# A change to a kernel

A Trainium2 kernel in raw Bass. Each change is traced through the code before it is run; then its result is given, and at the end why.

## The inputs

From the reference program:

~~~python
D_MODEL = 1024
BATCH = 1
SEQ = 1024
DEPTH = 1
CHUNK = 64
HEAD_DIM = 64
D_MIX = D_MODEL
ROPE_THETA = 10000.0
NORM_EPS = 1e-6
SUBLN_EPS = 1e-5
NEG_INF = -1e30
SWA_WIDTH = D_MIX // 2
SWA_HEADS = SWA_WIDTH // HEAD_DIM
SWA_KV_HEADS = 2
SWA_GROUP = SWA_HEADS // SWA_KV_HEADS
SWA_WINDOW = 128
SWA_WINDOW_CHUNKS = SWA_WINDOW // CHUNK
DIFF_WIDTH = D_MIX - SWA_WIDTH
DIFF_HEADS = DIFF_WIDTH // (2 * HEAD_DIM)
Q_BLOCK = 128
Q_A = SWA_HEADS * HEAD_DIM
K_A = SWA_KV_HEADS * HEAD_DIM
V_A = SWA_KV_HEADS * HEAD_DIM
G_A = SWA_WIDTH
Q_B = DIFF_HEADS * 2 * HEAD_DIM
K_B = DIFF_HEADS * 2 * HEAD_DIM
V_B = DIFF_HEADS * 2 * HEAD_DIM
G_B = DIFF_WIDTH
IN_COLS = [Q_A, K_A, V_A, G_A, Q_B, K_B, V_B, G_B]
SPLITS = [int(v) for v in np.cumsum(IN_COLS)[:-1]]
D_IN = int(sum(IN_COLS))
kernel_name = "hymba_swa_sink_diffattn_gated_trunk"
_drawn_inputs = setup_inputs
def setup_inputs(seed: int = 0) -> dict:
    key = jax.random.key(seed)
    ks = jax.random.split(key, 12)
    f32 = jnp.float32
    x = jax.random.normal(ks[0], (BATCH, SEQ, D_MODEL), f32)
    norm_w = 1.0 + 0.02 * jax.random.normal(ks[1], (DEPTH, D_MODEL), f32)
    w_in = jax.random.normal(ks[2], (DEPTH, D_MODEL, D_IN), f32) * D_MODEL ** -0.5
    sinks = 0.5 * jax.random.normal(ks[3], (DEPTH, SWA_HEADS), f32)
    lambda_q1 = 0.1 * jax.random.normal(ks[4], (DEPTH, HEAD_DIM), f32)
    lambda_k1 = 0.1 * jax.random.normal(ks[5], (DEPTH, HEAD_DIM), f32)
    lambda_q2 = 0.1 * jax.random.normal(ks[6], (DEPTH, HEAD_DIM), f32)
    lambda_k2 = 0.1 * jax.random.normal(ks[7], (DEPTH, HEAD_DIM), f32)
    subln_w = 1.0 + 0.02 * jax.random.normal(ks[8], (DEPTH, 2 * HEAD_DIM), f32)
    w_o = jax.random.normal(ks[9], (DEPTH, D_MIX, D_MODEL), f32) * D_MIX ** -0.5
    final_norm_w = 1.0 + 0.02 * jax.random.normal(ks[10], (D_MODEL,), f32)
    return {"x": x, "norm_w": norm_w, "w_in": w_in, "sinks": sinks,
            "lambda_q1": lambda_q1, "lambda_k1": lambda_k1,
            "lambda_q2": lambda_q2, "lambda_k2": lambda_k2,
            "subln_w": subln_w, "w_o": w_o, "final_norm_w": final_norm_w}
def setup_inputs(seed=0):
    import zlib
    import numpy as np
    out = dict(_drawn_inputs(seed))
    spreads = {}
    factors = {'norm_w': 3.843,
     'sinks': 64.0,
     'lambda_k1': 5.688,
     'lambda_q2': 6.038,
     'subln_w': 25.096,
     'final_norm_w': 8.493}
    for name, (base, spread) in spreads.items():
        noise = np.random.default_rng([zlib.crc32(name.encode()), seed]).standard_normal(out[name].shape)
        drawn = base * np.exp(spread * noise) if base else spread * noise
        out[name] = __import__('jax').numpy.asarray(drawn.astype(out[name].dtype))
    for name, factor in factors.items():
        out[name] = (out[name] * factor).astype(out[name].dtype)
    return out
~~~

## The kernel

This version passes the check below.

~~~python
from contextlib import ExitStack
import numpy as np
import concourse.bass as bass
from concourse import mybir
F32 = mybir.dt.float32
F32R = mybir.dt.float32r
ALU = mybir.AluOpType
ACT = mybir.ActivationFunctionType
AX_X = mybir.AxisListType.X
P = 128
S = 1024
D = 1024
HD = 64
KD = D // P
NS = S // P
HALF = 512
NEG = -1e30
CHUNK = 64
NB = 4
SCALE = HD ** -0.5
LAMBDA_INIT = 0.8 - 0.6
NORM_EPS = 1e-6
SUBLN_EPS = 1e-5
QA, KA, VA, GA, QB, KB, VB, GB = 0, 512, 640, 768, 1280, 1792, 2304, 2816
def weight_tiles():
    tiles = [("kb", 0), ("qb", 0), ("vb", 0)]
    for h, beside in zip(range(1, NB), (("va", 0), ("gb", 0), ("gb", 1))):
        tiles += [("kb", h), ("vb", h), ("qb", h), beside]
    tiles += [("qa", t) for t in range(4)] + [("ka", 0), ("gb", 2), ("gb", 3)] + [("ga", t) for t in range(4)]
    return tiles
TILES = weight_tiles()
NT = len(TILES)
STACKED = ("qb", "kb")
PROLOGUE = 4
WA = NB * NS
COLUMNS = {"qa": QA, "ka": KA, "va": VA, "ga": GA, "qb": QB, "kb": KB, "vb": VB, "gb": GB}
def make_plan():
    plan, waiting = [], []
    def project(half, a=0, b=3 * KD):
        plan.append(("proj", half, a, b))
    def after(half):
        plan.append(("copy", half))
        if half[1] == 1 and half[0] + 2 < NT:
            plan.append(("split", half[0] + 2))
        settle()
        waiting.append(half)
    def settle():
        for half in waiting:
            plan.append(("place", half))
            if TILES[half[0]][0] in STACKED:
                plan.append(("stack", half))
        waiting.clear()
    plan += [("xsquare", s) for s in range(3)] + [("xnorm", 0), ("split", 0)]
    for s in range(NS):
        plan += [("xsquare", s + 3)] if s + 3 < NS else []
        plan += [("xnorm", s + 1)] if s + 1 < NS else []
        plan += [("xturn", s)]
        plan += [("split", 1)] if s == 2 else []
        if s >= 3:
            half, a = [((0, 0), 0), ((0, 0), 12), ((1, 0), 0), ((1, 0), 12), ((0, 1), 0)][s - 3]
            project(half, a, 12 + a if s < NS - 1 else 24)
            if s != 3 and s != 5:
                after(half)
    plan += [("lambda",)]
    for half in ((1, 1), (2, 0), (2, 1)):
        project(half)
        after(half)
        if half == (2, 0):
            plan += [("scores", 0, 0), ("scores", 0, 1)]
    plan += [("softmax", 0)]
    fills = []
    for h in range(1, NB):
        n = 3 + 4 * (h - 1)
        fills += [[x] for x in ((n, 0), (n, 1), (n + 1, 0), (n + 1, 1), (n + 2, 0), (n + 3, 0), (n + 2, 1), (n + 3, 1))]
    n = 3 + 4 * (NB - 1)
    fills += [[(n + t, 0), (n + t, 1)] for t in range(4)]
    fills += [[(t, h)] for t in range(n + 4, NT) for h in range(2)]
    steps = WA + 2 * NS
    fills += [[] for _ in range(steps - len(fills))]
    windowed_gates = 0
    for w in range(steps):
        fill = fills[w]
        if fill:
            project(fill[0], 0, 12 if len(fill) == 1 else 24)
        if w + 1 < steps:
            plan += [("scores", w + 1, m) for m in range(2) if w + 1 < WA or m == (w + 1) % 2]
        if len(fill) == 2:
            after(fill[0])
        plan += [("turns", w)]
        if fill:
            project(fill[-1], 12 if len(fill) == 1 else 0, 24)
        if w + 1 < steps:
            plan += [("softmax", w + 1)]
        if fill:
            after(fill[-1])
        else:
            settle()
        plan += [("values", w)]
        if not fill and w >= WA:
            done = sum(st[0] == "split" for st in plan)
            plan += [("split", n) for n in range(done, min(done + 2, NT + KD))]
            ready = (w - WA + 1) // 2
            plan += [("gate", i) for i in range(windowed_gates, min(windowed_gates + 2, ready))]
            windowed_gates = min(windowed_gates + 2, ready)
    settle()
    plan += [("gate", i) for i in range(windowed_gates, NS)]
    done = sum(st[0] == "split" for st in plan)
    plan += [("split", n) for n in range(done, NT + KD)]
    plan += [("msplit", 0), ("msplit", 1)]
    for i in range(NS):
        plan += [("out", i), ("result", i)]
        plan += [("msplit", i + 2)] if i + 2 < NS else []
    return plan
PLAN = make_plan()
def build(nc, x, norm_w, w_in, sinks, lq1, lk1, lq2, lk2, subln_w, w_o, final_w, cos_t, sin_t, out):
    x_rows = x.rearrange("b (i p) d -> p (b i) d", p=P)
    out_rows = out.rearrange("b (i p) d -> p (b i) d", p=P)
    w_cols = w_in.rearrange("l (k p) c -> p (l k) c", p=P)
    with ExitStack() as ctx:
        def keep(name, shape, dt=F32):
            return ctx.enter_context(nc.sbuf_tensor(name, shape, dt))
        ident = keep("ident", [P, P])
        w_raw = keep("w_raw", [P, 2, KD, P])
        w_hi = keep("w_hi", [P, 2, KD, P], F32R)
        w_lo = keep("w_lo", [P, 2, KD, P], F32R)
        o_b = keep("o_b", [P, NB, NS, P])
        raw = keep("raw", [P, 2, HALF])
        swp = keep("swp", [P, 2, HALF])
        o_sq = keep("o_sq", [P, 4, P])
        minus_half = keep("minus_half", [P, 8])
        ss = keep("ss", [P, 6, 8])
        ms = keep("ms", [P, 6, 8])
        rstd = keep("rstd", [P, 6, 8])
        lam_in = keep("lam_in", [P, 4, HD])
        lam_s = keep("lam_s", [P, 8])
        lam_junk = keep("lam_junk", [P, 2, HD])
        neg_lam = keep("neg_lam", [P, 1])
        sub_w = keep("sub_w", [P, 1])
        sub_ws = keep("sub_ws", [P, 1])
        sink = keep("sink", [P, 8])
        neg_sink = keep("neg_sink", [P, 8])
        nmax = keep("nmax", [P, 2, 4])
        rsum = keep("rsum", [P, 2, 4])
        rinv = keep("rinv", [P, 2, 4])
        esink = keep("esink", [P, 2, 4])
        with ExitStack() as early:
            def first(name, shape, dt=F32):
                return early.enter_context(nc.sbuf_tensor(name, shape, dt))
            kb = first("kb", [P, 2, 2, S], F32R)
            qb = first("qb", [P, 2, 2, S], F32R)
            vb = first("vb", [P, 2, NS, P])
            qa = first("qa", [P, 4, S])
            va = first("va", [P, NS, P])
            pr = first("pr", [P, 2, S])
            at = first("at", [P, 2, S])
            aT = first("aT", [P, 2, HALF])
            cos = first("cos", [P, S])
            sin = first("sin", [P, S])
            xT_hi = first("xT_hi", [P, KD, S], F32R)
            xT_lo = first("xT_lo", [P, KD, S], F32R)
        with ExitStack() as tail:
            def last_of(name, shape, dt=F32):
                return tail.enter_context(nc.sbuf_tensor(name, shape, dt))
            ka = last_of("ka", [P, 2, S])
            mixA = last_of("mixA", [P, 4, S])
            gA = last_of("gA", [P, 4, S])
            mix_hi = last_of("mix_hi", [P, 2, KD, P], F32R)
            mix_lo = last_of("mix_lo", [P, 2, KD, P], F32R)
            x_again = last_of("x_again", [P, 2, D])
            y = last_of("y", [P, 2, D])
            res = last_of("res", [P, 2, D])
            fin_w = last_of("fin_w", [P, D])
            unused = last_of("unused", [P, D])
            wo_hi = last_of("wo_hi", [P, KD, D], F32R)
            wo_lo = last_of("wo_lo", [P, KD, D], F32R)
        x_in = o_b[:].rearrange("p h i e -> p (h i e)").rearrange("p (b d) -> p b d", d=D)
        mixB = o_b[:].rearrange("p h i e -> p h (i e)")
        norm_row = at[:, 1, :]
        at_a = at[:].rearrange("p b (h k) -> p b h k", h=4)
        pr_a = pr[:].rearrange("p b (h k) -> p b h k", h=4)
        def psum(name, shape):
            return ctx.enter_context(nc.psum_tensor(name, shape, F32))
        pS = psum("pS", [P, 2, 1024])
        pT = psum("pT", [P, 2, HALF])
        pO = psum("pO", [P, HALF])
        pP = psum("pP", [P, HALF])
        pS_a = pS[:].rearrange("p b (h k) -> p b h k", h=4)
        def sem(name):
            return ctx.enter_context(nc.semaphore(name))
        const_in = sem("const_in")
        norm_in = sem("norm_in")
        table_in = sem("table_in")
        x_in_s = [sem(f"x_in{b}") for b in range(4)]
        const_ok = sem("const_ok")
        lam_dot = sem("lam_dot")
        lam_exp = sem("lam_exp")
        x_ss = sem("x_ss")
        x_rstd = sem("x_rstd")
        x_norm = sem("x_norm")
        turn_ok = sem("turn_ok")
        turn_act = sem("turn_act")
        turn_dve = sem("turn_dve")
        xhi_ok = sem("xhi_ok")
        w_in_s = [sem(f"w_in{b}") for b in range(2)]
        w_hi_ok = sem("w_hi_ok")
        w_lo_ok = sem("w_lo_ok")
        proj_ok = sem("proj_ok")
        copy_ok = sem("copy_ok")
        gate_ok = sem("gate_ok")
        swap_s = [sem(f"swap{b}") for b in range(2)]
        rope_mul = sem("rope_mul")
        rope_ok = sem("rope_ok")
        stack_hi = sem("stack_hi")
        stack_lo = sem("stack_lo")
        stack_s = [sem(f"stack{b}") for b in range(2)]
        ka_zero = sem("ka_zero")
        scores_ok = [sem(f"scores_ok{m}") for m in range(2)]
        max_ok = [sem(f"max_ok{m}") for m in range(2)]
        exp_ok = [sem(f"exp_ok{m}") for m in range(2)]
        esink_ok = sem("esink_ok")
        at_ok = sem("at_ok")
        av_ok = sem("av_ok")
        o_copied = sem("o_copied")
        o_ss = sem("o_ss")
        o_rstd = sem("o_rstd")
        o_norm = sem("o_norm")
        mixa_ok = sem("mixa_ok")
        mhi_ok = sem("mhi_ok")
        mlo_ok = sem("mlo_ok")
        out_ok = sem("out_ok")
        y_ok = sem("y_ok")
        y_ss = sem("y_ss")
        y_rstd = sem("y_rstd")
        res_ok = sem("res_ok")
        x_again_s = [sem(f"x_again{b}") for b in range(2)]
        fin_in = sem("fin_in")
        stored = [sem(f"stored{b}") for b in range(2)]
        dve_chain = sem("dve_chain")
        pool_chain = sem("pool_chain")
        projs = [st[1] for st in PLAN if st[0] == "copy"]
        kind_of = [TILES[t][0] for t, _ in projs]
        number = {ph: n for n, ph in enumerate(projs)}
        n_attention = max(n for n, ph in enumerate(projs) if PLAN.index(("copy", ph)) < PLAN.index(("values", WA + 2 * NS - 1)))
        def count(n, kinds):
            return sum(k in kinds for k in kind_of[:n])
        ROTARY, VALUE, GATE = ("qa", "ka", "qb", "kb"), ("va", "vb"), ("ga", "gb")
        def bank_no(n):
            return n % 4 if n < PROLOGUE or n > n_attention else 4
        def bank(n):
            b = bank_no(n)
            return pP[:, :] if b == 4 else pS[:, b // 2, (b % 2) * HALF:(b % 2 + 1) * HALF]
        turns = []
        for st in PLAN:
            if st[0] == "xturn":
                turns += [("x", st[1], r) for r in range(2)]
            if st[0] == "place" and TILES[st[1][0]][0] in VALUE:
                turns.append(("v", st[1]))
            if st[0] == "place" and TILES[st[1][0]][0] == "gb":
                turns.append(("o", st[1]))
            if st[0] == "turns":
                w = st[1]
                n_turns = (w % NS + 4) // 4 if w < WA else (1 if w < WA + 2 else 2)
                turns += [("a", w, r) for r in range(n_turns)]
        turn_no = {t: n for n, t in enumerate(turns)}
        att_turns = [t for t in turns if t[0] == "a"]
        att_no = {t: n for n, t in enumerate(att_turns)}
        def turns_of(w):
            return [t for t in att_turns if t[1] == w]
        def turns_read(n, kinds):
            return sum(t[0] in kinds for t in turns[:n + 1])
        def wait_bank_free(pe, n):
            earlier = [j for j in range(n) if bank_no(j) == bank_no(n)]
            if earlier:
                pe.wait_ge(copy_ok, earlier[-1] + 1)
                if kind_of[earlier[-1]] in GATE:
                    pe.wait_ge(gate_ok, count(earlier[-1] + 1, GATE))
            if n > n_attention:
                pe.wait_ge(exp_ok[bank_no(n) // 2], WA + NS)
        def wait_stage_free(eng, n):
            if n < 2:
                return
            if kind_of[n - 2] == "gb":
                eng.wait_ge(turn_dve, turns_read(turn_no[("o", projs[n - 2])], ("x", "o")))
            elif kind_of[n - 2] == "ga":
                eng.wait_ge(gate_ok, count(n - 1, GATE))
            elif kind_of[n - 2] in VALUE:
                eng.wait_ge(turn_ok, turn_no[("v", projs[n - 2])] + 1)
            elif kind_of[n - 2] in STACKED:
                eng.wait_ge(stack_s[n % 2], stacked(n - 2))
            else:
                eng.wait_ge(rope_ok, count(n - 1, ROTARY))
        def swaps(n):
            return 64 * sum(kind_of[j] in ROTARY for j in range(n % 2, n + 1, 2))
        def stacked(n):
            return 16 * sum({"kb": 4, "qb": 8}.get(kind_of[j], 0) for j in range(n % 2, n + 1, 2))
        def tile_done(kind, j, half=1):
            return number[(TILES.index((kind, j)), half)] + 1
        def o_visit(w):
            return w // 4 if w < WA else NS + w - WA
        def visit(w):
            return w if w < WA else WA + (w - WA) // 2
        def o_stat(stat, v):
            return stat[:, 2 + v // 2, 4 * (v % 2):4 * (v % 2) + 4]
        def columns_a(i):
            return (P, P) if i == 0 else (CHUNK, P + CHUNK)
        block = ctx.enter_context(nc.Block())
        @block.sync
        def _(sp):
            def load_w(n):
                if n >= NT + KD:
                    return
                if n >= 2:
                    sp.wait_ge(w_hi_ok, n - 1)
                    sp.wait_ge(w_lo_ok, n - 1)
                b = n % 2
                if n >= NT:
                    e = n - NT
                    dst = w_raw[:, b].rearrange("p k c -> p (k c)")
                    for g in range(2):
                        r = g * 4 * HD + e * HD if e < 4 else e * P + g * HD
                        sp.dma_start(dst[g * HD:(g + 1) * HD], w_o[0, r:r + HD, :]).then_inc(w_in_s[b], 16)
                    return
                kind, j = TILES[n]
                for g in range(2):
                    if kind in ("qa", "ga"):
                        c = COLUMNS[kind] + g * 4 * HD + j * HD
                        sp.dma_start(w_raw[:, b, :, g * HD:(g + 1) * HD], w_cols[:, :, c:c + HD]).then_inc(w_in_s[b], 16)
                    else:
                        c = COLUMNS[kind] + j * P
                        k = slice(g * KD // 2, (g + 1) * KD // 2)
                        sp.dma_start(w_raw[:, b, k, :], w_cols[:, k, c:c + P]).then_inc(w_in_s[b], 16)
            sp.dma_start(x_in[:, 0, :], x_rows[:, 0, :]).then_inc(x_in_s[0], 16)
            sp.dma_start(norm_row, norm_w[0:1, :].broadcast_to([P, D])).then_inc(norm_in, 16)
            for b in range(1, 4):
                sp.dma_start(x_in[:, b, :], x_rows[:, b, :]).then_inc(x_in_s[b], 16)
            load_w(0)
            load_w(1)
            for dst, src in ((lam_in[:, 0], lq1[0:1, :].broadcast_to([P, HD])),
                             (lam_in[:, 1], lk1[0:1, :].broadcast_to([P, HD])),
                             (lam_in[:, 2], lq2[0:1, :].broadcast_to([P, HD])),
                             (lam_in[:, 3], lk2[0:1, :].broadcast_to([P, HD])),
                             (sub_w[:], subln_w.rearrange("l e -> e l")),
                             (sink[:], sinks[0:1, :].broadcast_to([P, 8]))):
                sp.dma_start(dst, src).then_inc(const_in, 16)
            sp.dma_start(cos[:], cos_t).then_inc(table_in, 16)
            sp.dma_start(sin[:], sin_t).then_inc(table_in, 16)
            for st in PLAN:
                if st[0] == "xturn" and st[1] + 4 < NS:
                    s = st[1] + 4
                    sp.wait_ge(turn_ok, 2 * st[1] + 2)
                    sp.dma_start(x_in[:, s % 4, :], x_rows[:, s, :]).then_inc(x_in_s[s % 4], 16)
                if st[0] == "split":
                    load_w(st[1] + 2)
                if st[0] == "copy" and TILES[st[1][0]][0] in ROTARY:
                    n = number[st[1]]
                    sp.wait_ge(copy_ok, n + 1)
                    for q in range(4):
                        to, fr = 32 * q, 32 * (q ^ 1)
                        sp.dma_start(swp[to:to + 32, n % 2, :], raw[fr:fr + 32, n % 2, :]).then_inc(swap_s[n % 2], 16)
                if st[0] == "stack":
                    (t, half), n = st[1], number[st[1]]
                    kind, j = TILES[t]
                    frames = slice(half * HALF, (half + 1) * HALF)
                    low, high = slice(0, HD), slice(HD, P)
                    hi, lo = swp[:, n % 2, :], raw[:, n % 2, :]
                    sp.wait_ge(stack_lo, count(n + 1, STACKED))
                    if kind == "kb":
                        if j >= 2:
                            for m in range(2):
                                sp.wait_ge(scores_ok[m], NS * (j - 1))
                        k = kb[:, j % 2].bitcast(F32)
                        copies = [(k[low, 0, frames], hi[low]), (k[high, 0, frames], lo[low]),
                                  (k[low, 1, frames], lo[high]), (k[high, 1, frames], hi[high])]
                    else:
                        if j >= 1:
                            for m in range(2):
                                sp.wait_ge(scores_ok[m], NS * (j - 1) + 4 * (half + 1))
                        q = qb[:].bitcast(F32)
                        copies = [(q[low, 0, 0, frames], hi[low]), (q[low, 1, 0, frames], lo[low]),
                                  (q[high, 0, 0, frames], lo[low]), (q[high, 1, 0, frames], hi[low]),
                                  (q[low, 0, 1, frames], lo[high]), (q[low, 1, 1, frames], hi[high]),
                                  (q[high, 0, 1, frames], hi[high]), (q[high, 1, 1, frames], lo[high])]
                    for dst, src in copies:
                        sp.dma_start(dst, src).then_inc(stack_s[n % 2], 16)
                if st == ("msplit", 0):
                    sp.wait_ge(rope_ok, count(len(projs), ROTARY))
                    sp.dma_start(fin_w[:], final_w.rearrange("(o d) -> o d", o=1).broadcast_to([P, D])).then_inc(fin_in, 16)
                    sp.wait_ge(av_ok, len(att_turns))
                    for b in range(2):
                        sp.dma_start(x_again[:, b, :], x_rows[:, b, :]).then_inc(x_again_s[b], 16)
                if st[0] == "result":
                    i = st[1]
                    sp.wait_ge(res_ok, i + 1)
                    sp.dma_start(out_rows[:, i, :], res[:, i % 2, :]).then_inc(stored[i % 2], 16)
                    if i + 2 < NS:
                        sp.dma_start(x_again[:, i % 2, :], x_rows[:, i + 2, :]).then_inc(x_again_s[i % 2], 16)
            for b in range(2):
                sp.wait_ge(stored[b], 16 * NS // 2)
        @block.tensor
        def _(pe):
            def turn(t, blocks):
                n = turn_no[t]
                if n >= 2 and turns[n - 2][0] in ("x", "o"):
                    pe.wait_ge(turn_dve, turns_read(n - 2, ("x", "o")))
                elif n >= 2:
                    pe.wait_ge(turn_act, turns_read(n - 2, ("a", "v")))
                for k, src in enumerate(blocks):
                    tr = pe.transpose(pT[:, n % 2, k * P:(k + 1) * P], src, ident[:])
                tr.then_inc(turn_ok, 1)
            pe.wait_ge(const_ok, 1)
            for st in PLAN:
                if st[0] == "xturn":
                    s = st[1]
                    pe.wait_ge(x_norm, s + 1)
                    for r in range(2):
                        turn(("x", s, r), [x_in[:, s % 4, (4 * r + k) * P:(4 * r + k + 1) * P] for k in range(4)])
                if st[0] == "proj":
                    (t, half), a, b = st[1:]
                    n = number[st[1]]
                    if a == 0:
                        if half == 0:
                            pe.wait_ge(w_hi_ok, t + 1)
                            pe.wait_ge(w_lo_ok, t + 1)
                        if t == 0:
                            pe.wait_ge(turn_dve, NS * (half + 1))
                        wait_bank_free(pe, n)
                    frames = slice(half * HALF, (half + 1) * HALF)
                    for q in range(a, b):
                        k, part = q // 3, q % 3
                        w = (w_hi, w_hi, w_lo)[part][:, t % 2, k, :]
                        xt = (xT_hi, xT_lo, xT_hi)[part][:, k, frames]
                        mm = pe.matmul(bank(n), w, xt, start=(q == 0), stop=(q == 3 * KD - 1))
                    if b == 3 * KD:
                        mm.then_inc(proj_ok, 1)
                if st[0] == "place" and TILES[st[1][0]][0] in VALUE:
                    n = number[st[1]]
                    pe.wait_ge(copy_ok, n + 1)
                    turn(("v", st[1]), [raw[:, n % 2, k * P:(k + 1) * P] for k in range(4)])
                if st[0] == "place" and TILES[st[1][0]][0] == "gb":
                    t, half = st[1]
                    h = TILES[t][1]
                    pe.wait_ge(o_norm, 2 * h + half + 1)
                    turn(("o", st[1]), [o_b[:, h, 4 * half + k, :] for k in range(4)])
                if st[0] == "scores" and st[1] < WA:
                    w, m = st[1:]
                    h, i = w // NS, w % NS
                    if i in (0, NS // 2) and m == 0:
                        for kind in ("kb", "qb"):
                            n = tile_done(kind, h, 2 * i // NS) - 1
                            pe.wait_ge(stack_s[n % 2], stacked(n))
                    if w == 0:
                        pe.wait_ge(copy_ok, PROLOGUE)
                    else:
                        pe.wait_ge(exp_ok[m], w)
                    keys = (i + 1) * P
                    for c in range(0, keys, HALF):
                        e = min(keys, c + HALF)
                        for v in range(2):
                            mm = pe.matmul(pS[:, m, c:e], qb[:, v, m, i * P:(i + 1) * P], kb[:, h % 2, m, c:e],
                                           start=(v == 0), stop=(v == 1))
                    mm.then_inc(scores_ok[m], 1)
                if st[0] == "scores" and st[1] >= WA:
                    w, m = st[1:]
                    i = (w - WA) // 2
                    if i == 0:
                        pe.wait_ge(rope_ok, count(tile_done("ka", 0), ROTARY))
                    pe.wait_ge(exp_ok[m], visit(w))
                    c, nk = columns_a(i)
                    for t in range(4):
                        mm = pe.matmul(pS_a[:, m, t, c:c + nk], qa[:, t, i * P:(i + 1) * P],
                                       ka[:, m, (i + 1) * P - nk:(i + 1) * P], start=True, stop=True)
                    mm.then_inc(scores_ok[m], 1)
                if st[0] == "turns":
                    w = st[1]
                    pe.wait_ge(at_ok, w + 1)
                    for t in turns_of(w):
                        if w < WA:
                            turn(t, [at[:, w % 2, k * P:(k + 1) * P]
                                     for k in range(4 * t[2], min(4 * t[2] + 4, w % NS + 1))])
                        else:
                            c = (t[2] if w >= WA + 2 else 1) * P
                            turn(t, [at_a[:, w % 2, hh, c:c + P] for hh in range(4)])
                if st[0] == "values":
                    w = st[1]
                    if o_visit(w) >= 1 and (w >= WA or w % 4 == 0):
                        pe.wait_ge(o_copied, o_visit(w))
                    for t in turns_of(w):
                        pe.wait_ge(turn_act, turns_read(turn_no[t], ("a", "v")))
                        src = aT[:, att_no[t] % 2, :]
                        if w < WA:
                            h, i = w // NS, w % NS
                            if i in (0, 4) and t[2] == 0:
                                v = ("v", (TILES.index(("vb", h)), i // 4))
                                pe.wait_ge(turn_act, turns_read(turn_no[v], ("a", "v")))
                            for k in range(4 * t[2], min(4 * t[2] + 4, i + 1)):
                                mm = pe.matmul(pO[:, (i % 4) * P:(i % 4 + 1) * P], src[:, (k % 4) * P:(k % 4 + 1) * P],
                                               vb[:, h % 2, k, :], start=(k == 0), stop=(k == i))
                        else:
                            i = (w - WA) // 2
                            if i == 0:
                                v = ("v", (TILES.index(("va", 0)), 1))
                                pe.wait_ge(turn_act, turns_read(turn_no[v], ("a", "v")))
                            k = i - len(turns_of(w)) + 1 + t[2]
                            mm = pe.matmul(pO[:, :], va[:, k, :], src, start=(t is turns_of(w)[0]),
                                           stop=(t is turns_of(w)[-1]))
                        mm.then_inc(av_ok, 1)
                if st[0] == "out":
                    i = st[1]
                    b = i % 2
                    if i == 0:
                        for m in range(2):
                            pe.wait_ge(exp_ok[m], WA + NS)
                        pe.wait_ge(w_hi_ok, NT + KD)
                        pe.wait_ge(w_lo_ok, NT + KD)
                    if i >= 2:
                        pe.wait_ge(y_ok, i - 1)
                    pe.wait_ge(mlo_ok, i + 1)
                    for c in range(2):
                        cols = slice(c * HALF, (c + 1) * HALF)
                        for q in range(3 * KD):
                            k, part = q // 3, q % 3
                            mm = pe.matmul(pS[:, b, cols], (mix_hi, mix_hi, mix_lo)[part][:, b, k, :],
                                           (wo_hi, wo_lo, wo_hi)[part][:, k, cols], start=(q == 0), stop=(q == 3 * KD - 1))
                    mm.then_inc(out_ok, 1)
        @block.scalar
        def _(act):
            def copy(out_, in_, scale=1.0):
                return nc.scalar.activation(out_, in_, ACT.Copy, scale=scale)
            for st in PLAN:
                if st[0] == "lambda":
                    act.wait_ge(lam_dot, 2)
                    nc.scalar.activation(lam_s[:, 2:4], lam_s[:, 0:2], ACT.Exp).then_inc(lam_exp, 1)
                if st[0] == "xsquare":
                    s = st[1]
                    act.wait_ge(x_in_s[s % 4], 16 * (s // 4 + 1))
                    if s:
                        act.wait_ge(x_ss, s)
                    nc.scalar.activation(pr[:, 0, :], x_in[:, s % 4, :], ACT.Square,
                                         accum_out=ss[:, 0, s:s + 1]).then_inc(x_ss, 1)
                if st[0] == "xturn":
                    s = st[1]
                    for r in range(2):
                        n = turn_no[("x", s, r)]
                        act.wait_ge(turn_ok, n + 1)
                        copy(xT_hi[:, 4 * r:4 * r + 4, s * P:(s + 1) * P],
                             pT[:, n % 2, :].rearrange("p (k s) -> p k s", k=4)).then_inc(xhi_ok, 1)
                if st[0] == "split":
                    n = st[1]
                    act.wait_ge(w_in_s[n % 2], 32 * (n // 2 + 1))
                    if n < NT:
                        if n >= 2:
                            act.wait_ge(proj_ok, number[(n - 2, 1)] + 1)
                        copy(w_hi[:, n % 2], w_raw[:, n % 2]).then_inc(w_hi_ok, 1)
                    else:
                        if n == NT:
                            act.wait_ge(proj_ok, len(projs))
                        copy(wo_hi[:, n - NT, :], w_raw[:, n % 2].rearrange("p k c -> p (k c)")).then_inc(w_hi_ok, 1)
                if st[0] == "copy":
                    n = number[st[1]]
                    act.wait_ge(proj_ok, n + 1)
                    wait_stage_free(act, n)
                    if kind_of[n] in GATE:
                        nc.scalar.activation(raw[:, n % 2, :], bank(n), ACT.Tanh, scale=0.5).then_inc(copy_ok, 1)
                    else:
                        copy(raw[:, n % 2, :], bank(n), SCALE if kind_of[n][0] == "q" else 1.0).then_inc(copy_ok, 1)
                if st[0] == "stack":
                    n = number[st[1]]
                    act.wait_ge(rope_ok, count(n + 1, ROTARY))
                    copy(swp[:, n % 2, :].bitcast(F32R), raw[:, n % 2, :]).then_inc(stack_hi, 1)
                if st[0] == "place" and TILES[st[1][0]][0] in VALUE:
                    n = turn_no[("v", st[1])]
                    (t, half), j = st[1], TILES[st[1][0]][1]
                    act.wait_ge(turn_ok, n + 1)
                    if TILES[t][0] == "vb":
                        if j >= 2:
                            act.wait_ge(av_ok, sum(x_[1] < NS * (j - 1) for x_ in att_turns))
                        dst = vb[:, j % 2, 4 * half:4 * half + 4, :]
                    else:
                        dst = va[:, 4 * half:4 * half + 4, :]
                    copy(dst, pT[:, n % 2, :].rearrange("p (k s) -> p k s", k=4)).then_inc(turn_act, 1)
                if st[0] == "softmax":
                    w = st[1]
                    if w < WA:
                        keys = (w % NS + 1) * P
                        if w >= 1:
                            act.wait_ge(at_ok, w)
                        for m in range(2):
                            act.wait_ge(max_ok[m], w + 1)
                            nc.scalar.activation(pr[:, m, 0:keys], pS[:, m, 0:keys], ACT.Exp, bias=nmax[:, m, 0:1],
                                                 accum_out=rsum[:, m, 0:1]).then_inc(exp_ok[m], 1)
                    else:
                        m, i = w % 2, (w - WA) // 2
                        c, nk = columns_a(i)
                        act.wait_ge(at_ok, w if w < WA + 1 else w - 1)
                        act.wait_ge(max_ok[m], visit(w) + 1)
                        for t in range(4):
                            e = nc.scalar.activation(pr_a[:, m, t, c:c + nk], pS_a[:, m, t, c:c + nk], ACT.Exp,
                                                     bias=nmax[:, m, t:t + 1], accum_out=rsum[:, m, t:t + 1])
                        e.then_inc(exp_ok[m], 1)
                        nc.scalar.activation(esink[:, 1, :], esink[:, 0, :], ACT.Exp).then_inc(esink_ok, 1)
                if st[0] == "turns":
                    for t in turns_of(st[1]):
                        n, a = turn_no[t], att_no[t]
                        act.wait_ge(turn_ok, n + 1)
                        if a >= 2:
                            act.wait_ge(av_ok, a - 1)
                        width = P * min(4, st[1] % NS + 1 - 4 * t[2]) if st[1] < WA else HALF
                        copy(aT[:, a % 2, 0:width], pT[:, n % 2, 0:width]).then_inc(turn_act, 1)
                if st[0] == "values":
                    w = st[1]
                    if w >= WA or w % 4 == 3:
                        act.wait_ge(av_ok, att_no[turns_of(w)[-1]] + 1)
                    if w < WA and w % 4 == 3:
                        h, i = w // NS, w % NS
                        if w >= 7:
                            act.wait_ge(o_ss, w // 4)
                        nc.scalar.activation(o_sq[:], pO[:].rearrange("p (k e) -> p k e", k=4), ACT.Square)
                        copy(o_b[:, h, i - 3:i + 1, :], pO[:].rearrange("p (k e) -> p k e", k=4)).then_inc(o_copied, 1)
                    if w >= WA:
                        i, r = (w - WA) // 2, slice((w % 2) * HD, (w % 2 + 1) * HD)
                        copy(mixA[r, :, i * P:(i + 1) * P], pO[r, :].rearrange("p (k e) -> p k e", k=4)).then_inc(o_copied, 1)
                if st[0] == "msplit":
                    i = st[1]
                    if i == 0:
                        act.wait_ge(av_ok, len(att_turns))
                        act.wait_ge(turn_dve, turns_read(len(turns) - 1, ("x", "o")))
                    act.wait_ge(mixa_ok, i + 1)
                    if i >= 2:
                        act.wait_ge(out_ok, i - 1)
                    copy(mix_hi[:, i % 2, 0:4, :], mixA[:, :, i * P:(i + 1) * P])
                    copy(mix_hi[:, i % 2, 4:8, :], mixB[:, :, i * P:(i + 1) * P]).then_inc(mhi_ok, 1)
                if st[0] == "result":
                    i = st[1]
                    act.wait_ge(y_ok, i + 1)
                    if i >= 2:
                        act.wait_ge(stored[i % 2], 16 * (i // 2))
                    nc.scalar.activation(res[:, i % 2, :], y[:, i % 2, :], ACT.Square,
                                         accum_out=ss[:, 1, i:i + 1]).then_inc(y_ss, 1)
        @block.vector
        def _(dve):
            chain = [0]
            def link(ins):
                chain[0] += 1
                ins.then_inc(dve_chain, 1)
                dve.wait_ge(dve_chain, chain[0])
            for st in PLAN:
                if st[0] == "lambda":
                    dve.wait_ge(const_in, 16 * 6)
                    for j in range(2):
                        nc.vector.tensor_tensor_reduce(out=lam_junk[:, j], in0=lam_in[:, 2 * j], in1=lam_in[:, 2 * j + 1], scale=1.0,
                                                       scalar=0.0, op0=ALU.mult, op1=ALU.add,
                                                       accum_out=lam_s[:, j:j + 1]).then_inc(lam_dot, 1)
                    link(nc.vector.tensor_scalar(neg_sink[:], sink[:], -1.0, None, ALU.mult))
                    link(nc.vector.tensor_scalar(sub_ws[:], sub_w[:], (1.0 - LAMBDA_INIT) * 0.5, None, ALU.mult))
                    dve.wait_ge(lam_exp, 1)
                    link(nc.vector.tensor_tensor(lam_s[:, 4:5], lam_s[:, 2:3], lam_s[:, 3:4], ALU.subtract))
                    link(nc.vector.tensor_scalar(neg_lam[:], lam_s[:, 4:5], -1.0, -LAMBDA_INIT, ALU.mult, ALU.add))
                if st[0] == "xnorm":
                    s = st[1]
                    if s == 0:
                        dve.wait_ge(norm_in, 16)
                    dve.wait_ge(x_rstd, s + 1)
                    nc.vector.scalar_tensor_tensor(out=x_in[:, s % 4, :], in0=x_in[:, s % 4, :], scalar=rstd[:, 0, s:s + 1],
                                                   in1=norm_row, op0=ALU.mult, op1=ALU.mult).then_inc(x_norm, 1)
                if st[0] == "xturn":
                    s = st[1]
                    for r in range(2):
                        n = turn_no[("x", s, r)]
                        dve.wait_ge(xhi_ok, 2 * s + r + 1)
                        hi = xT_hi[:, 4 * r:4 * r + 4, s * P:(s + 1) * P]
                        nc.vector.tensor_tensor(xT_lo[:, 4 * r:4 * r + 4, s * P:(s + 1) * P],
                                                pT[:, n % 2, :].rearrange("p (k s) -> p k s", k=4),
                                                hi.bitcast(F32), ALU.subtract).then_inc(turn_dve, 1)
                if st[0] == "copy" and TILES[st[1][0]][0] in GATE:
                    n = number[st[1]]
                    dve.wait_ge(copy_ok, n + 1)
                    (t, half), j = st[1], TILES[st[1][0]][1]
                    if TILES[t][0] == "ga":
                        dve.wait_ge(av_ok, sum(x_[1] < WA for x_ in att_turns))
                        dst = gA[:, j, half * HALF:(half + 1) * HALF]
                    else:
                        dst = swp[:, n % 2, :]
                    nc.vector.scalar_tensor_tensor(out=dst, in0=raw[:, n % 2, :], scalar=1.0, in1=bank(n),
                                                   op0=ALU.add, op1=ALU.mult).then_inc(gate_ok, 1)
                if st[0] == "place":
                    (t, half), n = st[1], number[st[1]]
                    kind, j = TILES[t]
                    frames = slice(half * HALF, (half + 1) * HALF)
                    if kind in ROTARY:
                        dve.wait_ge(rope_mul, count(n + 1, ROTARY))
                        if kind in STACKED:
                            places = [(slice(0, P), raw[:, n % 2, :])]
                        elif kind == "qa":
                            places = [(slice(0, P), qa[:, j, frames])]
                        else:
                            half_rows = [slice(m * HD, (m + 1) * HD) for m in range(2)]
                            places = [(r, ka[r, m, frames]) for m, r in enumerate(half_rows)]
                            dve.wait_ge(ka_zero, 1)
                        for rows, dst in places:
                            sum_ = nc.vector.tensor_tensor(dst, raw[rows, n % 2, :], swp[rows, n % 2, :], ALU.add)
                        sum_.then_inc(rope_ok, 1)
                    if kind == "gb":
                        tn = turn_no[("o", st[1])]
                        dve.wait_ge(turn_ok, tn + 1)
                        dve.wait_ge(gate_ok, count(n + 1, GATE))
                        nc.vector.scalar_tensor_tensor(out=mixB[:, j, frames], in0=pT[:, tn % 2, :], scalar=sub_ws[:, 0:1],
                                                       in1=swp[:, n % 2, :], op0=ALU.mult,
                                                       op1=ALU.mult).then_inc(turn_dve, 1)
                if st[0] == "stack":
                    n = number[st[1]]
                    dve.wait_ge(stack_hi, count(n + 1, STACKED))
                    nc.vector.tensor_tensor(raw[:, n % 2, :].bitcast(F32R), raw[:, n % 2, :], swp[:, n % 2, :],
                                            ALU.subtract).then_inc(stack_lo, 1)
                if st[0] == "gate":
                    i = st[1]
                    dve.wait_ge(o_copied, NS + 2 * i + 2)
                    dve.wait_ge(gate_ok, count(len(projs), GATE))
                    rows = mixA[:, :, i * P:(i + 1) * P]
                    nc.vector.scalar_tensor_tensor(out=rows, in0=rows, scalar=0.5, in1=gA[:, :, i * P:(i + 1) * P],
                                                   op0=ALU.mult, op1=ALU.mult).then_inc(mixa_ok, 1)
                if st[0] == "softmax" and st[1] < WA:
                    w = st[1]
                    keys = (w % NS + 1) * P
                    for m in range(2):
                        dve.wait_ge(scores_ok[m], w + 1)
                        link(nc.vector.memset(pS[0:CHUNK, m, keys - CHUNK:keys], NEG))
                        nc.vector.tensor_reduce(nmax[:, m, 0:1], pS[:, m, 0:keys], AX_X, ALU.max,
                                                negate=True).then_inc(max_ok[m], 1)
                    for m in range(2):
                        dve.wait_ge(exp_ok[m], w + 1)
                    link(nc.vector.reciprocal(rinv[:, :, 0:1], rsum[:, :, 0:1]))
                    link(nc.vector.tensor_scalar(rinv[:, 1, 1:2], rinv[:, 1, 0:1], neg_lam[:, 0:1], None, ALU.mult))
                    link(nc.vector.tensor_scalar(pr[:, 1, 0:keys], pr[:, 1, 0:keys], rinv[:, 1, 1:2], None, ALU.mult))
                    if w >= 2:
                        dve.wait_ge(turn_ok, turn_no[turns_of(w - 2)[-1]] + 1)
                    nc.vector.scalar_tensor_tensor(out=at[:, w % 2, 0:keys], in0=pr[:, 0, 0:keys], scalar=rinv[:, 0, 0:1],
                                                   in1=pr[:, 1, 0:keys], op0=ALU.mult, op1=ALU.add).then_inc(at_ok, 1)
                if st[0] == "softmax" and st[1] >= WA:
                    w = st[1]
                    m, i = w % 2, (w - WA) // 2
                    c, nk = columns_a(i)
                    dve.wait_ge(scores_ok[m], visit(w) + 1)
                    link(nc.vector.memset(pS_a[0:CHUNK, m, :, 3 * CHUNK:4 * CHUNK], NEG))
                    if i > 0:
                        link(nc.vector.memset(pS_a[CHUNK:P, m, :, CHUNK:2 * CHUNK], NEG))
                    link(nc.vector.tensor_reduce(nmax[:, m, :], pS_a[:, m, :, c:c + nk], AX_X, ALU.max, negate=True))
                    link(nc.vector.tensor_tensor(nmax[:, m, :], nmax[:, m, :], neg_sink[:, 4 * m:4 * m + 4], ALU.min))
                    nc.vector.tensor_tensor(esink[:, 0, :], nmax[:, m, :], neg_sink[:, 4 * m:4 * m + 4],
                                            ALU.subtract).then_inc(max_ok[m], 1)
                    dve.wait_ge(exp_ok[m], visit(w) + 1)
                    dve.wait_ge(esink_ok, w - WA + 1)
                    link(nc.vector.tensor_tensor(rsum[:, m, :], rsum[:, m, :], esink[:, 1, :], ALU.add))
                    link(nc.vector.reciprocal(rinv[:, m, :], rsum[:, m, :]))
                    dve.wait_ge(turn_ok, turn_no[turns_of(w - 2)[-1]] + 1)
                    if w < WA + 2:
                        nc.vector.memset(at_a[:, m, :, 0:CHUNK], 0.0)
                    nc.vector.tensor_tensor(at_a[:, m, :, c:c + nk], pr_a[:, m, :, c:c + nk],
                                            rinv[:, m, :].unsqueeze(2).broadcast_to([P, 4, nk]), ALU.mult).then_inc(at_ok, 1)
                if st[0] == "values" and st[1] < WA and st[1] % 4 == 3:
                    v = o_visit(st[1])
                    dve.wait_ge(o_copied, v + 1)
                    nc.vector.tensor_reduce(o_stat(ss, v), o_sq[:], AX_X, ALU.add).then_inc(o_ss, 1)
                if st[0] == "values" and st[1] % 4 == 0 and 4 <= st[1] <= WA:
                    v = o_visit(st[1]) - 1 if st[1] < WA else NS - 1
                    dve.wait_ge(o_rstd, v + 1)
                    rows = o_b[:, v // 2, 4 * (v % 2):4 * (v % 2) + 4, :]
                    nc.vector.tensor_tensor(rows, rows, o_stat(rstd, v).unsqueeze(2).broadcast_to([P, 4, P]),
                                            ALU.mult).then_inc(o_norm, 1)
                if st[0] == "msplit":
                    i = st[1]
                    dve.wait_ge(mhi_ok, i + 1)
                    for g, mix in enumerate((mixA, mixB)):
                        lo = nc.vector.tensor_tensor(mix_lo[:, i % 2, 4 * g:4 * g + 4, :], mix[:, :, i * P:(i + 1) * P],
                                                     mix_hi[:, i % 2, 4 * g:4 * g + 4, :].bitcast(F32), ALU.subtract)
                    lo.then_inc(mlo_ok, 1)
                if st[0] == "result":
                    i = st[1]
                    b = i % 2
                    if i == 0:
                        dve.wait_ge(fin_in, 16)
                    dve.wait_ge(out_ok, i + 1)
                    dve.wait_ge(x_again_s[b], 16 * (i // 2 + 1))
                    nc.vector.tensor_tensor(y[:, b, :], pS[:, b, :], x_again[:, b, :], ALU.add).then_inc(y_ok, 1)
                    dve.wait_ge(y_rstd, i + 1)
                    nc.vector.scalar_tensor_tensor(out=res[:, b, :], in0=y[:, b, :], scalar=rstd[:, 1, i:i + 1],
                                                   in1=fin_w[:], op0=ALU.mult, op1=ALU.mult).then_inc(res_ok, 1)
        @block.gpsimd
        def _(pool):
            chain = [0]
            def link(ins):
                chain[0] += 1
                ins.then_inc(pool_chain, 1)
                pool.wait_ge(pool_chain, chain[0])
            def inverse_root(stat, sums, scale, eps, done):
                mean, root = stat
                link(nc.gpsimd.tensor_scalar(mean, sums, scale, eps, ALU.mult, ALU.add))
                nc.gpsimd.tensor_tensor(root, mean, minus_half[:, 0:root.shape[1]], ALU.pow).then_inc(done, 1)
            link(nc.gpsimd.memset(minus_half[:], -0.5))
            link(nc.gpsimd.memset(ident[:], 0.0))
            nc.gpsimd.affine_select(out=ident[:], in_=ident[:], compare_op=ALU.not_equal, fill=1.0, base=0,
                                    pattern=[[-1, P]], channel_multiplier=1).then_inc(const_ok, 1)
            for st in PLAN:
                if st[0] == "xnorm":
                    s = st[1]
                    pool.wait_ge(x_ss, s + 1)
                    inverse_root((ms[:, 0, s:s + 1], rstd[:, 0, s:s + 1]), ss[:, 0, s:s + 1], 1.0 / D, NORM_EPS, x_rstd)
                if st[0] == "split":
                    n = st[1]
                    pool.wait_ge(w_hi_ok, n + 1)
                    if n < NT:
                        nc.gpsimd.tensor_tensor(w_lo[:, n % 2], w_raw[:, n % 2], w_hi[:, n % 2].bitcast(F32),
                                                ALU.subtract).then_inc(w_lo_ok, 1)
                    else:
                        nc.gpsimd.tensor_tensor(wo_lo[:, n - NT, :], w_raw[:, n % 2].rearrange("p k c -> p (k c)"),
                                                wo_hi[:, n - NT, :].bitcast(F32), ALU.subtract).then_inc(w_lo_ok, 1)
                if st[0] == "copy" and TILES[st[1][0]][0] in ROTARY:
                    n = number[st[1]]
                    half = st[1][1]
                    frames = slice(half * HALF, (half + 1) * HALF)
                    if n == 0:
                        pool.wait_ge(table_in, 32)
                    pool.wait_ge(swap_s[n % 2], swaps(n))
                    nc.gpsimd.tensor_tensor(raw[:, n % 2, :], raw[:, n % 2, :], cos[:, frames], ALU.mult)
                    nc.gpsimd.tensor_tensor(swp[:, n % 2, :], swp[:, n % 2, :], sin[:, frames],
                                            ALU.mult).then_inc(rope_mul, 1)
                if st == ("values", 3 * NS - 1):
                    for m in range(2):
                        pool.wait_ge(scores_ok[m], 3 * NS)
                    nc.gpsimd.memset(ka[:], 0.0).then_inc(ka_zero, 1)
                if st[0] == "values" and st[1] < WA and st[1] % 4 == 3:
                    v = o_visit(st[1])
                    pool.wait_ge(o_ss, v + 1)
                    inverse_root((o_stat(ms, v), o_stat(rstd, v)), o_stat(ss, v), 1.0 / P, SUBLN_EPS, o_rstd)
                if st[0] == "result":
                    i = st[1]
                    pool.wait_ge(y_ss, i + 1)
                    inverse_root((ms[:, 1, i:i + 1], rstd[:, 1, i:i + 1]), ss[:, 1, i:i + 1], 1.0 / D, NORM_EPS, y_rstd)
def rotary_tables():
    inv_freq = (1.0 / (np.float32(10000.0) ** (np.arange(0, HD, 2, dtype=np.float32) / np.float32(HD)))).astype(np.float32)
    freqs = np.arange(S, dtype=np.float32)[None, :] * inv_freq[:, None]
    c, s = np.cos(freqs.astype(np.float64)), np.sin(freqs.astype(np.float64))
    return (np.concatenate([c, c] * 2).astype(np.float32), np.concatenate([-s, s] * 2).astype(np.float32))
_INS = ["x", "norm_w", "w_in", "sinks", "lambda_q1", "lambda_k1", "lambda_q2", "lambda_k2", "subln_w", "w_o",
        "final_norm_w"]
def kernel(**inputs):
    import concourse.bacc as bacc
    from concourse.bass_utils import run_bass_kernel_spmd
    nc = bacc.Bacc("TRN2", target_bir_lowering=False, num_devices=1)
    arrays, args = {}, []
    cos_t, sin_t = rotary_tables()
    for name, a in [(n, inputs[n]) for n in _INS] + [("cos", cos_t), ("sin", sin_t)]:
        arrays[f"in_{name}"] = np.ascontiguousarray(a)
        args.append(nc.dram_tensor(f"in_{name}", arrays[f"in_{name}"].shape, F32, kind="ExternalInput").ap())
    args.append(nc.dram_tensor("out", (1, S, D), F32, kind="ExternalOutput").ap())
    build(nc, *args)
    r = run_bass_kernel_spmd(nc, [arrays], core_ids=[0])
    return r.results[0]["out"]
~~~

## The check

Each version is built for the chip and then run in the instruction-level simulator with its race detector on. The run must end, and the outputs must be finite and agree with the reference within bounds. A version can fail by a data race, a semaphore race, a deadlock, NaN or inf, wrong values, a read of memory that it has not written, or a refusal by the build. The simulator fills memory that was never written with NaN and refuses most reads of bytes that still belong to an earlier tile.

## Change 1, to the kernel above

~~~diff
--- before.py
+++ after.py
@@ -35,13 +35,17 @@
 WA = NB * NS
 COLUMNS = {"qa": QA, "ka": KA, "va": VA, "ga": GA, "qb": QB, "kb": KB, "vb": VB, "gb": GB}
 def make_plan():
-    plan, waiting = [], []
+    plan, waiting, loads = [], [], []
     def project(half, a=0, b=3 * KD):
         plan.append(("proj", half, a, b))
     def after(half):
+        for n in loads:
+            plan.append(("load", n + 2))
+        loads.clear()
         plan.append(("copy", half))
         if half[1] == 1 and half[0] + 2 < NT:
             plan.append(("split", half[0] + 2))
+            loads.append(half[0] + 2)
         settle()
         waiting.append(half)
     def settle():
@@ -50,12 +54,12 @@
             if TILES[half[0]][0] in STACKED:
                 plan.append(("stack", half))
         waiting.clear()
-    plan += [("xsquare", s) for s in range(3)] + [("xnorm", 0), ("split", 0)]
+    plan += [("xsquare", s) for s in range(3)] + [("xnorm", 0)]
     for s in range(NS):
         plan += [("xsquare", s + 3)] if s + 3 < NS else []
         plan += [("xnorm", s + 1)] if s + 1 < NS else []
         plan += [("xturn", s)]
-        plan += [("split", 1)] if s == 2 else []
+        plan += [("split", s - 2)] if s in (2, 3) else [("load", s - 2)] if s in (4, 5) else []
         if s >= 3:
             half, a = [((0, 0), 0), ((0, 0), 12), ((1, 0), 0), ((1, 0), 12), ((0, 1), 0)][s - 3]
             project(half, a, 12 + a if s < NS - 1 else 24)
@@ -98,14 +102,15 @@
         plan += [("values", w)]
         if not fill and w >= WA:
             done = sum(st[0] == "split" for st in plan)
-            plan += [("split", n) for n in range(done, min(done + 2, NT + KD))]
+            for n in range(done, min(done + 2, NT + KD)):
+                plan += [("split", n), ("load", n + 2)]
             ready = (w - WA + 1) // 2
             plan += [("gate", i) for i in range(windowed_gates, min(windowed_gates + 2, ready))]
             windowed_gates = min(windowed_gates + 2, ready)
-    settle()
     plan += [("gate", i) for i in range(windowed_gates, NS)]
     done = sum(st[0] == "split" for st in plan)
-    plan += [("split", n) for n in range(done, NT + KD)]
+    for n in range(done, NT + KD):
+        plan += [("split", n), ("load", n + 2)]
     plan += [("msplit", 0), ("msplit", 1)]
     for i in range(NS):
         plan += [("out", i), ("result", i)]
@@ -349,8 +354,8 @@
                     s = st[1] + 4
                     sp.wait_ge(turn_ok, 2 * st[1] + 2)
                     sp.dma_start(x_in[:, s % 4, :], x_rows[:, s, :]).then_inc(x_in_s[s % 4], 16)
-                if st[0] == "split":
-                    load_w(st[1] + 2)
+                if st[0] == "load":
+                    load_w(st[1])
                 if st[0] == "copy" and TILES[st[1][0]][0] in ROTARY:
                     n = number[st[1]]
                     sp.wait_ge(copy_ok, n + 1)
~~~

### Trace

1. Hunks, in order.
 - `make_plan` gets a list `loads`. `after` first emits `("load", n + 2)` for each pending n, clears the list, and then emits the copy. After a split it records the split number. This touches w_raw, w_in_s, w_hi_ok and w_lo_ok through SP.
 - Split 0 leaves the line before the loop. Splits 0 and 1 are now emitted at s=2 and s=3, and loads 2 and 3 at s=4 and s=5.
 - The late splits in the windowed steps and after them each get `("load", n + 2)`. The `settle()` after the step loop goes.
 - SP calls `load_w(st[1])` on "load" instead of `load_w(st[1] + 2)` on "split".

2. Sizes for the hand runs. TILES holds 3 + 3*4 + 4 + 3 + 4 = 26 entries, so NT=26 and NT+KD=34. Loads 0 and 1 are issued ahead of the plan, so 2 to 33 must each appear once, in rising order, before their own split.

3. Is any load missing or doubled? s=4 and s=5 give 2 and 3. `after((t,1))` with t+2 < 26 emits split t+2 and records it; the next `after` emits load t+4. For t=0 to 23 that gives loads 4 to 27. The last record is n=25, made at `after((23,1))`; `after((24,0))` flushes it as load 27. The late splits 26 to 33 emit loads 28 to 35, and `if n >= NT + KD: return` drops 34 and 35. Each of 2 to 33 appears exactly once.

4. Is each load ahead of its split? Prologue: the `after` order is (0,0) at s=4, (1,0) at s=6, (0,1) at s=7, then (1,1), (2,0), (2,1). Split 2 is emitted at `after((0,1))`, behind load 2 of s=4. Load 4 comes at the head of `after((1,1))`, followed by copy (1,1) and split 3, whose load 3 was at s=5. Load 5 is at the head of `after((2,0))`, and split 4 is in `after((2,1))`. Middle trip, h=1: tile 5 is qb and tile 6 is va, with `after` order (5,0),(6,0),(5,1),(6,1). Split 7 is recorded at (5,1), load 9 goes out at (6,1) together with split 8, and load 10 goes out at `after((7,0))`. Split 9 is at `after((7,1))`. Last trip: load 26 at `after((23,0))`, load 27 at `after((24,0))`, and split 26 at w=42. The order holds.

5. Can `load_w` overwrite w_raw while it is still read? Load n waits `sp.wait_ge(w_hi_ok, n - 1)` and `sp.wait_ge(w_lo_ok, n - 1)`. Splits run in rising order on ACT and Pool, so those values mean ACT's and Pool's reads of slot n%2 for split n-2 are complete. For n=2 both values are 1, which is split 0. A later issue point keeps both waits.

6. Could w_in_s be met by the wrong increments? Split n waits `32 * (n // 2 + 1)`. Load n+2 on that slot is issued only after split n has finished, so two loads never share the semaphore in flight. The DMA page's warning about two DMAs counting on one semaphore concerns partial fills; here both DMAs of a load must reach their full count to make 32.

7. SP is in order, and loads now stand behind other SP work. Does that close a cycle? Take load 4: SP has earlier swaps and stacks before it, and needs w_lo_ok 3 from split 2. Pool reaches split 2 after its muls for copy (0,1), which need the swap DMAs that SP issued at copy (0,1), before load 4. ACT's split 2 needs proj_ok for (0,1), earlier in the plan, and load 2. Nothing there needs a later SP step.

8. Stack waits now sit ahead of a load. `kb` with j=2 is tile 7, whose halves fall at w=8 and 9; the stack waits for 8 scores per m, made by w=7. `qb` with j=1 is tile 5: half 0 is filled at w=4 and stacked at w=5, needing 4 scores; half 1 is filled at w=6 and stacked at w=7, needing 8, of which the last, scores 7, was emitted at w=6. These are all earlier plan steps, so the load behind them is still reached.

9. Split 0 moved to s=2. ACT then has xsquare 0 to 5 and xturn 0 to 2 before it. xsquare 4 and 5 need the x reloads, which SP issues at xturn 0 and 1 after turn_ok 2 and 4. Pool has xnorm 0 to 3 before it. None needs w_hi. The first reader outside the splits is PE at s=3: `pe.wait_ge(w_hi_ok, t + 1)` with t=0, after both splits in the plan. Tile 1 is first projected at s=5 and waits for 2. ACT's splits 0 and 1 overwrite no earlier projection weights.

10. Did anything lean on split 0 standing between the ACT squares? The reuse of `pr[:, 0, :]` is ordered by `act.wait_ge(x_ss, s)`, independent of the split.

11. The removed `settle()`: does `waiting` hold a half there? fills has 24 + 4 + 14 = 42 entries and steps is 48. At w=42 the fill is empty, so `settle()` runs in the loop and places (25,1). Steps 43 to 47 add nothing, so the removed call was empty.

12. Late splits: at w=42 `done` is 26, giving split 26, load 28, split 27, load 29. w=43 gives 28 and 29, w=44 gives 30 and 31, w=45 gives 32 and 33. That is the old SP sequence. wo_hi overlays xT_hi; ACT waits `proj_ok, len(projs)` at n==NT, and Pool's wo_lo follows w_hi_ok. Both stay as they were.

13. Could a DMA have been covered only by a `load_w` wait that now comes later? Swaps wait copy_ok, and ACT's copy has passed `wait_stage_free`. Stacks wait stack_lo and scores_ok. x reloads wait turn_ok. fin_w, which overlays cos, waits all of rope_ok. x_again waits av_ok. Each names its own readers.

14. Python side: every engine tests `st[0]` before using `st[1]`, so a "load" tuple with an integer falls through elsewhere. `PLAN.index` and the `done` counts look only at copy, values and split. No operand, shape or tensor is added.

15. Weighing. Nothing found breaks. The riskiest moved access is the w_raw refill, now later on SP and behind stack waits; the w_hi_ok and w_lo_ok pair at n-1 closes the overwrite, and the plan order of steps 4, 7 and 8 closes the deadlock. The forecast is that the version will pass, with a slight chance of an overlooked cycle.

Verdict before the run: it passes the check (chance of passing: 95 in 100).

### Result

The version passed the check.

## Why change 1 passed

A near version deadlocked:

~~~text
DeadlockException: Deadlock detected!
simulate(): machine quiescent with 24 timeline(s) still parked — deadlock:
  core 0 I-3559: parked on SemWait { wait: SyncWait { sync_type: semaphore, id: 117, ant_name: Some("w_in0"), wait_mode: sem_ge_imm, wait_value: Some(64), wait_reg: None }, receive_overhead_ns: 4 }
  core 0 I-4528: parked on SemWait { wait: SyncWait { sync_type: semaphore, id: 128, ant_name: Some("stack_hi"), wait_mode: sem_ge_imm, wait_value: Some(2), wait_reg: None }, receive_overhead_ns: 7 }
[cut]
~~~

From that version to this one:

~~~diff
--- before.py
+++ after.py
@@ -60,5 +60,5 @@
         plan += [("xnorm", s + 1)] if s + 1 < NS else []
         plan += [("xturn", s)]
-        plan += [("split", s - 2)] if s in (2, 3) else []
+        plan += [("split", s - 2)] if s in (2, 3) else [("load", s - 2)] if s in (4, 5) else []
         if s >= 3:
             half, a = [((0, 0), 0), ((0, 0), 12), ((1, 0), 0), ((1, 0), 12), ((0, 1), 0)][s - 3]
@@ -66,5 +66,5 @@
             if s != 3 and s != 5:
                 after(half)
-    plan += [("load", 2), ("load", 3), ("lambda",)]
+    plan += [("lambda",)]
     for half in ((1, 1), (2, 0), (2, 1)):
         project(half)
~~~

The program order of each engine decides this, and the code shows it. `after((0,1))` at s=7 emits copy (0,1), split 2, then place and stack of (1,0). ACT's split 2 waits `32 * (n // 2 + 1)` = 64 on w_in0, so load 2 must reach SP before SP's stack (1,0). Here `("load", s - 2)` puts load 2 at s=4 and load 3 at s=5. Load 2 waits only for both halves of split 0, emitted at s=2.

The near version emitted loads 2 and 3 after the loop, behind that stack. SP stops there at `sp.wait_ge(stack_lo, count(n + 1, STACKED))`, value 2. DVE must give that, and it waits for stack_hi 2. ACT gives stack_hi in its own stack step, behind split 2, which waits for load 2. The cycle is SP, DVE, ACT, SP. The message prints two of its edges: w_in0 at 64 and stack_hi at 2. The SP wait is likely in the cut part.

Later loads keep the same property: for loads 4 to 27, load n+2 opens the `after` that follows split n's, ahead of its own split, and loads 28 to 33 stand directly behind splits 26 to 31. The buffer stays safe because `load_w` still waits for w_hi_ok and w_lo_ok at n-1.

On a chip. No chip run of this version is shown, and a pass in the simulator leaves that open.

The trace in hindsight. The forecast was right. Step 4 decided it: load 2 at s=4 stands ahead of split 2 in `after((0,1))`, and load 3 at s=5 ahead of split 3. Step 7 is thin: for load 4 it names swaps and stacks and walks only the swap, never stack (1,0), the SP wait that closed the near version's cycle. It does name ACT's need of load 2, but not that ACT's part of stack (1,0) stands behind split 2. The counts of 26 tiles, 42 fills and 48 steps recount correctly, as do loads 2 to 33. The pass settles the doubt about an overlooked cycle for this plan.

To carry over. When loads become separate plan entries on an in-order queue, check that each load precedes its consumer in the plan, and also precedes every wait on its own queue that needs work standing behind that consumer on the consumer's engine.
